# A change to a kernel

A Trainium2 kernel in raw Bass. Each change is traced through the code before it is run; then its result is given, and at the end why.

## The inputs

From the reference program:

~~~python
D_MODEL = 1024
BATCH = 1
SEQ = 512
DEPTH = 2
DEC_BATCH = 8
DEC_SEQ = 4
PAST_LEN = 4096
PAGE_SIZE = 128
ML_HEADS = 4
ML_DK = 64
ML_DV = 64
ML_W = ML_HEADS * ML_DV
GD_HEADS = 4
GD_DK = 128
GD_DV = 128
GD_KW = GD_HEADS * GD_DK
GD_VW = GD_HEADS * GD_DV
GD_CONV = 4
GD_CONV_CH = 2 * GD_KW + GD_VW
HG_HEADS = 4
HG_DK = 64
HG_DV = 64
HG_W = HG_HEADS * HG_DV
MIX_W = ML_W + GD_VW + HG_W
D_FF = -(-8 * D_MODEL // (3 * 256)) * 256
CHUNK = 64
EPS = 1e-6
NEG = -1e30
IN_SIZES = (ML_HEADS * ML_DK, ML_HEADS * ML_DK, ML_W, ML_W, ML_HEADS, ML_HEADS,
            GD_KW, GD_KW, GD_VW, GD_VW, GD_HEADS, GD_HEADS,
            HG_HEADS * HG_DK, HG_HEADS * HG_DK, HG_W, HG_W)
IN_WIDTH = sum(IN_SIZES)
kernel_name = 'hymba_style_mlstm_gdn_hgrn2_step'
_drawn_inputs = setup_inputs
def setup_inputs(seed: int = 0) -> dict:
    key = jax.random.key(seed)
    ks = jax.random.split(key, 24)
    f32 = jnp.float32
    def nrm(k, shape, scale):
        return jax.random.normal(k, shape, f32) * scale
    dt = jnp.exp(jax.random.uniform(ks[14], (DEPTH, GD_HEADS), f32, math.log(1e-3), math.log(0.1)))
    return {
        'x_prompt': nrm(ks[0], (BATCH, SEQ, D_MODEL), 1.0),
        'x_sample': nrm(ks[1], (DEC_BATCH, DEC_SEQ, D_MODEL), 1.0),
        'state_mlstm_C': nrm(ks[2], (DEPTH, DEC_BATCH, ML_HEADS, ML_DK, ML_DV), 0.1),
        'state_mlstm_n': jnp.abs(nrm(ks[3], (DEPTH, DEC_BATCH, ML_HEADS, ML_DK), 0.1)),
        'state_mlstm_m': nrm(ks[4], (DEPTH, DEC_BATCH, ML_HEADS), 0.5),
        'state_gdn_S': nrm(ks[5], (DEPTH, DEC_BATCH, GD_HEADS, GD_DK, GD_DV), 0.1),
        'state_gdn_conv': nrm(ks[6], (DEPTH, DEC_BATCH, GD_CONV - 1, GD_CONV_CH), 1.0),
        'state_hgrn_S': nrm(ks[7], (DEPTH, DEC_BATCH, HG_HEADS, HG_DK, HG_DV), 0.3),
        'norm1_w': 1.0 + nrm(ks[8], (DEPTH, D_MODEL), 0.02),
        'w_in': nrm(ks[9], (DEPTH, D_MODEL, IN_WIDTH), D_MODEL ** -0.5),
        'ml_i_bias': nrm(ks[10], (DEPTH, ML_HEADS), 0.1),
        'ml_f_bias': 3.0 + 3.0 * jax.random.uniform(ks[11], (DEPTH, ML_HEADS), f32),
        'ml_norm_w': 1.0 + nrm(ks[12], (DEPTH, ML_DV), 0.02),
        'gd_conv_w': nrm(ks[13], (DEPTH, GD_CONV, GD_CONV_CH), GD_CONV ** -0.5),
        'gd_A_log': jnp.log(jax.random.uniform(ks[15], (DEPTH, GD_HEADS), f32, 1.0, 16.0)),
        'gd_dt_bias': dt + jnp.log(-jnp.expm1(-dt)),
        'gd_norm_w': 1.0 + nrm(ks[16], (DEPTH, GD_DV), 0.02),
        'hg_lower_bounds': nrm(ks[17], (DEPTH, HG_HEADS * HG_DK), 0.1),
        'hg_norm_w': 1.0 + nrm(ks[18], (DEPTH, HG_DV), 0.02),
        'w_out': nrm(ks[19], (DEPTH, MIX_W, D_MODEL), MIX_W ** -0.5),
        'norm2_w': 1.0 + nrm(ks[20], (DEPTH, D_MODEL), 0.02),
        'w_gate_up': nrm(ks[21], (DEPTH, D_MODEL, 2 * D_FF), D_MODEL ** -0.5),
        'w_down': nrm(ks[22], (DEPTH, D_FF, D_MODEL), D_FF ** -0.5),
        'final_norm_w': 1.0 + nrm(ks[23], (D_MODEL,), 0.02),
    }
def setup_inputs(seed=0):
    import zlib
    import numpy as np
    out = dict(_drawn_inputs(seed))
    spreads = {}
    factors = {'ml_norm_w': 13.414,
     'gd_norm_w': 12.957,
     'hg_norm_w': 7.52,
     'norm2_w': 2.942,
     'final_norm_w': 8.462}
    for name, (base, spread) in spreads.items():
        noise = np.random.default_rng([zlib.crc32(name.encode()), seed]).standard_normal(out[name].shape)
        drawn = base * np.exp(spread * noise) if base else spread * noise
        out[name] = __import__('jax').numpy.asarray(drawn.astype(out[name].dtype))
    for name, factor in factors.items():
        out[name] = (out[name] * factor).astype(out[name].dtype)
    return out
~~~

## The kernel

This version passes the check below. Parts that the changes do not touch are left out, as marked.

~~~python
from contextlib import ExitStack, contextmanager
import numpy as np
import concourse.bass as bass
from concourse import mybir
F32 = mybir.dt.float32
F32R = mybir.dt.float32r
ALU = mybir.AluOpType
ACT = mybir.ActivationFunctionType
AX = mybir.AxisListType
P = 128
D, SEQ, DEPTH, NSEQ, DSEQ = 1024, 512, 2, 8, 4
SAMP = NSEQ * DSEQ
# ... lines 13 to 15 left out
H = 4
DKM, DKG, DKH = 64, 128, 64
# ... lines 18 to 30 left out
I2, OG2 = 0, 256
# ... lines 32 to 36 left out
def constants():
# ... lines 38 to 57 left out
    b, tt = np.meshgrid(np.arange(NSEQ), np.arange(k), indexing="ij")
# ... lines 59 to 70 left out
    sig = Signals(nc)
# ... lines 72 to 76 left out
def bc(ap, *shape):
    return ap.broadcast_to(list(shape))
def tile_rows(i):
    return SAMP if i == NT - 1 else P
class Memory:
    def __init__(self, nc, stack, const_at, n_const):
# ... lines 83 to 88 left out
        self.bank = [stack.enter_context(nc.psum_tensor(f"bank{i}", [P, 512], F32)) for i in range(8)]
# ... lines 90 to 120 left out
        self.S_hg = self.take(2, 1, DKH)
# ... lines 122 to 142 left out
    def take(self, *shape):
        ap = self.view(self.top, *shape)
        self.top += int(np.prod(shape))
        assert self.top <= self.words
        return ap
# ... lines 148 to 154 left out
def setup_phase(nc, m, d):
# ... lines 156 to 160 left out
    with phase(nc) as (sig, block):
        @block.sync
        def _(sp):
# ... lines 164 to 171 left out
        def _(pool):
            pool.memset(m.tokp[:, NT - 1], 0.0)
        @block.tensor
        def _(pe):
# ... lines 176 to 192 left out
        def _(dve):
# ... lines 194 to 215 left out
        def _(act):
# ... lines 217 to 235 left out
        self.sig, self.raw, self.highs, self.lows = sig, raw, high, low
# ... lines 237 to 277 left out
    for half in range(2):
# ... lines 279 to 281 left out
    for half in range(2):
# ... lines 283 to 286 left out
    act.activation(rstd, rstd, ACT.Exp, scale=-0.5).then_inc(sig["rstd"], 1)
class Moving:
    def __init__(self, sig, made, high, low):
        self.sig, self.made, self.highs, self.lows = sig, made, high, low
    def high(self, act, k, wait=True):
        if wait:
            act.wait_ge(self.sig["h_made"], k + 1)
        act.copy(self.highs[:, k], self.made[:, k]).then_inc(self.sig["h_high"], 1)
# ... lines 295 to 298 left out
def norm_apply(dve, m, sig, h, w, rstd, behind, base=0):
    dve.wait_ge(sig["rstd"], 1)
    for k in range(KT + 1):
        if k < KT:
            dve.scalar_tensor_tensor(out=h.made[:, k], in0=m.x[:, k], scalar=w[:, k:k + 1], in1=rstd,
                                     op0=ALU.mult, op1=ALU.mult).then_inc(sig["h_made"], 1)
# ... lines 305 to 307 left out
def feature_group(pe, m, sig, slabs, h, n, g, h_base=None):
# ... lines 309 to 323 left out
def input_phase(nc, m, d, l):
# ... lines 325 to 341 left out
    FLAT = ((1, GD_G, 520), (0, ML_VO, 520), (2, HG_IG, 512))
# ... lines 343 to 355 left out
    with parts, phase(nc) as (sig, block):
# ... lines 357 to 361 left out
        def _(sp):
# ... lines 363 to 373 left out
            for key, name, n in (("ibias", "ml_i_bias", 4), ("fbias", "ml_f_bias", 4), ("negA", "gd_A_log", 4),
                                 ("dtb", "gd_dt_bias", 4), ("mlw", "ml_norm_w", 64), ("hgw", "hg_norm_w", 64),
                                 ("gdw", "gd_norm_w", 128)):
                sp.dma_start(rows[key], bc(d[name][one, :], P, n)).then_inc(sig["small_loaded"], 16)
# ... lines 378 to 383 left out
        def _(pe):
# ... lines 385 to 424 left out
        def evacuate(eng, copy, mine):
            read = sig[("first_banks_read", "last_banks_read")[mine]]
            def features(g, prompt, sample):
                for t in (2 * mine, 2 * mine + 1):
                    eng.wait_ge(sig["bank_done"], 8 * g + 2 * t + 1)
                    copy(prompt(t)[:, 0:HALF], m.bank[2 * t][:, 0:HALF]).then_inc(read, 1)
                    eng.wait_ge(sig["bank_done"], 8 * g + 2 * t + 2)
                    copy(prompt(t)[:, HALF:SEQ], m.bank[2 * t + 1][:, 0:SEQ - HALF])
                    copy(sample(t), m.bank[2 * t + 1][:, SEQ - HALF:HALF]).then_inc(read, 1)
# ... lines 434 to 447 left out
        def stream(eng, split, copy, mine, convolve, norm, behind):
# ... lines 449 to 469 left out
            def others():
# ... lines 471 to 473 left out
                for u, (kind, what) in enumerate(units, FIRST):
# ... lines 475 to 478 left out
                    place, _, width = FLAT[n]
# ... lines 480 to 490 left out
        def _(act):
# ... lines 492 to 495 left out
            def norm(u, a):
# ... lines 497 to 500 left out
                for half in range(2) if a >= 0 else ():
                    act.wait_ge(sig["first_banks_read"], 2 * (u // 4 * 2) + 4 + half + 1)
                    act.activation(norm_sq[half], norm_sq[half], ACT.Exp, scale=-0.5).then_inc(sig["inverse_norm"], 1)
# ... lines 504 to 547 left out
        def _(dve):
            def copy(o, i):
                if len(o.shape) == 3:
                    i = i.rearrange("p (b n) -> p b n", b=NSEQ)
                return dve.tensor_copy(o, i)
            def convolve(t):
# ... lines 554 to 556 left out
                for tap in range(CONV):
                    src, w = m.gdF[:, t, tap:tap + SEQ], taps[:, tap, t:t + 1]
                    if tap == 0:
                        dve.tensor_scalar(acc[b], src, w, None, ALU.mult).then_inc(sig[f"conv{b}"], 1)
                    else:
                        dve.wait_ge(sig[f"conv{b}"], t // 2 * 4 + tap)
                        dve.scalar_tensor_tensor(out=acc[b], in0=src, scalar=w, in1=acc[b],
                                                 op0=ALU.mult, op1=ALU.add).then_inc(sig[f"conv{b}"], 1)
            def norm(u, a):
                for half in range(2) if a >= 0 else ():
# ... lines 567 to 569 left out
                    dve.scalar_tensor_tensor(out=x, in0=x, scalar=DKG ** -0.5 if t < H else 1.0, in1=norm_sq[half],
                                             op0=ALU.mult, op1=ALU.mult).then_inc(sig["normed"], 1)
# ... lines 572 to 595 left out
        def _(pool):
# ... lines 597 to 604 left out
            for j in range(CONV):
# ... lines 606 to 609 left out
                pool.tensor_tensor(dst, m.gdS[:, :, :, j:j + DSEQ], wj, ALU.mult).then_inc(sig["tap_scaled"], 1)
                if j > 0:
# ... lines 612 to 614 left out
                    pool.tensor_tensor(sacc, sacc, stmp, ALU.add).then_inc(sig["tap_added"], 1)
# ... lines 616 to 620 left out
def prep_phase(nc, m, d, l):
# ... lines 622 to 628 left out
    with phase(nc) as (sig, block):
        @block.sync
        def _(sp):
# ... lines 632 to 638 left out
        def _(pe):
# ... lines 640 to 644 left out
        def _(pool):
# ... lines 646 to 654 left out
        def _(dve):
# ... lines 656 to 658 left out
            dve.tensor_tensor(fy[:, :, 0:4], t0[:, :, 0, F0:F0 + 4], bc(rows["fbias"].unsqueeze(1), P, NT, 4),
                              ALU.add).then_inc(sig["fy_ready"], 1)
            dve.tensor_tensor(fy[:, :, 4:8], t0[:, :, 1, A1:A1 + 4], bc(rows["dtb"].unsqueeze(1), P, NT, 4),
                              ALU.add).then_inc(sig["fy_ready"], 1)
# ... lines 663 to 676 left out
            dve.tensor_scalar(rows["negA"], rows["negA"], -1.0, None, ALU.mult).then_inc(sig["rates_negated"], 1)
# ... lines 678 to 680 left out
            dve.tensor_tensor(pos, pos, ab[:, :, 4:8], ALU.add).then_inc(sig["softplus"], 1)
# ... lines 682 to 685 left out
        def _(act):
# ... lines 687 to 692 left out
            act.activation(ab, ab, ACT.Exp, scale=-1.0).then_inc(sig["fy_ln"], 1)
            act.wait_ge(sig["fy_ln"], 1)
            act.activation(ab, ab, ACT.Ln, bias=1.0).then_inc(sig["fy_ln"], 1)
def sample_states(m):
    m.top = m.gdF_at
    st = {"S_gd": m.take(H, NSEQ, DKG), "C_ml": m.take(2, NSEQ, DKM + 1), "S_hg": m.take(2, NSEQ, DKH),
# ... lines 699 to 712 left out
        half, pair = slice(64 * (h % 2), 64 * (h % 2) + 64), h // 2
# ... lines 714 to 718 left out
def store_states(sp, m, d, l, st, who, last_m, sig):
    one = bass.ds(l, 1)
    for h in range(H):
        half, pair = slice(64 * (h % 2), 64 * (h % 2) + 64), h // 2
        sp.dma_start(d[who + "_S"][one, :, h].rearrange("o b k v -> k (o b) v"), st["S_gd"][:, h]
                     ).then_inc(sig["state_stored"], 16)
        sp.dma_start(d[who + "_C"][one, :, h].rearrange("o b k v -> k (o b) v"),
                     st["C_ml"][half, pair, :, 0:DKM]).then_inc(sig["state_stored"], 16)
        sp.dma_start(d[who + "_n"][one, :, h].rearrange("o b (k x) -> k (o b) x", x=1),
                     st["C_ml"][half, pair, :, DKM:]).then_inc(sig["state_stored"], 16)
# ... lines 729 to 732 left out
HALVES = tuple((odd, slice(64 * odd, 64 * odd + 64)) for odd in range(2))
def chunk_phase(nc, m, st, nseq, c, d=None, l=None, prompt=None):
    sample = c is None
    L = DSEQ if sample else P
    T = nseq * L
# ... lines 738 to 750 left out
    def heads(ap, n=None):
        return ap.rearrange("p (h n) -> p h n", h=H)
# ... lines 753 to 769 left out
    sqk, r = spot(0, T), spot(0, DKG)
    sqq, u = spot(1, T), spot(1, DKG)
    p1 = spot(2, T)
    ug, og = spot(3, T), m.view(first + 3 * H * DKG, H * DKG)
    Dg, kdec = spot(4, T), spot(4, DKG)
# ... lines 775 to 777 left out
    hk, bH, hlf, hkd, mk = (m.take(2, T) for _ in range(5))
    hkdT, mks = (m.take(2 * P), m.take(2 * P)) if sample else \
        (a.rearrange("p x t -> p (x t)") for a in (hkd, mk))
    lev = m.take(nl, 2, T)
    lk = [m.take(2, T) for _ in range(2)]
    hacc, htmp = t4(), [t4(), t4()]
    hms, hog = m.take(4), m.take(H * DKH)
    vext = m.take(H, DKM + 1)
    ua, ma, M, mW = t4(), t4(), t4(), t4()
    wexp = t4()
    bcol, acol, gend, emt, den, mms, kw = (m.take(12 if i == 0 else 4) for i in range(7))
    mog = m.take(H * DKM)
    m_sq = m.take(H * DKM) if sample else hlf.rearrange("p x t -> p (x t)")
    lbm, lbn = m.take(2), m.take(2)
    mix = m.take(MIX) if sample else m.view(at, MIX)
# ... lines 793 to 799 stand in the diff
        seqrow = m.c("seq_of_row", T)
    else:
        kx, qx, hqx, mqx = kd, qd, hqe, mqw
    M0, M1, H0, H1, G0, G1, G2, G3 = m.bank
    if sample:
        gt = lambda a, z: m.gdC[:, a:z, :]
        mlF, hgF = (lambda a, z: m.mlF[:, a:z, SEQ:]), (lambda a, z: m.hgF[:, a:z, SEQ:])
        tk = lambda g, a, z: m.tokp[0:T, tile, g, a:z]
        gates_src = m.gates[0:T, tile, :]
        hTc = m.hT[:, :, SEQ:]
    else:
# ... lines 811 to 813 left out
        tk = lambda g, a, z: m.tokp[:, bass.ds(c, 1), g, a:z].rearrange("p o n -> p (o n)")
# ... lines 815 to 819 left out
    pair_of = lambda h: (slice(64 * (h % 2), 64 * (h % 2) + 64), h // 2)
    def flat(ap):
        return ap.rearrange("p h t -> p (h t)")
    def seqs(ap):
        return ap.rearrange("p x (b j) -> p x b j", b=nseq)
    mcol = m.mcol_s if sample else m.mcol
    with phase(nc) as (sig, block):
        if sample:
            @block.sync
            def _(sp):
# ... lines 830 to 833 left out
        def _(act):
            def rstd(ms, n, ready, name):
                act.wait_ge(sig[ready], H)
                act.activation(ms, ms, ACT.Ln, scale=1.0 / n, bias=EPS).then_inc(sig[name], 1)
                act.wait_ge(sig[name], 1)
                act.activation(ms, ms, ACT.Exp, scale=-0.5).then_inc(sig[name], 1)
# ... lines 840 to 843 left out
            def norm(i):
# ... lines 845 to 848 left out
                act.activation(flat(sq), flat(sq), ACT.Exp, scale=-0.5).then_inc(sig["norm_ready"], 1)
            act.copy(gates[0:T, :], gates_src).then_inc(sig["gates_taken"], 1)
# ... lines 851 to 853 left out
            else:
                act.copy(kn, gt(4, 8)).then_inc(sig["gd_kn"], 1)
# ... lines 856 to 860 left out
            act.activation(EA[0:T], EA[0:T], ACT.Exp, scale=-1.0).then_inc(sig["gd_EA"], 1)
# ... lines 862 to 870 left out
            for odd, half in HALVES:
                act.copy(hq[half, odd::2, :], hgF(0, 2)[half]).then_inc(sig["hg_q"], 1)
            act.wait_ge(sig["ml_arows"], 1)
            act.copy(flat(ma), M0[:, 0:W]).then_inc(sig["ml_a_taken"], 1)
            act.wait_ge(sig["gd_X0"], 1)
            act.copy(flat(X[0:T]), G2[0:T, 0:W]).then_inc(sig["X_ready"], 1)
            act.mul(mk, mlF(2, 4), DKM ** -0.5).then_inc(sig["ml_k"], 1)
            for odd, half in HALVES:
                act.copy(mq[half, odd::2, :], mlF(0, 2)[half]).then_inc(sig["ml_q"], 1)
            def inverse(lv):
                if lv > 1:
                    act.wait_ge(sig["X_turned"], lv - 1)
                    act.copy(flat(Y[0:T]), G2[0:T, 0:W]).then_inc(sig["Y_taken"], 1)
                act.wait_ge(sig["inv_p1"], lv)
                act.copy(flat(p1[0:T]), G0[0:T, 0:W]).then_inc(sig["inv_p1_taken"], 1)
            def hg_decays():
# ... lines 887 to 889 left out
                act.activation(bH, bH, ACT.Exp).then_inc(sig["hg_eb"], 1)
                act.activation(hkd, hkd, ACT.Exp, scale=-1.0).then_inc(sig["hg_ekd"], 1)
                act.mul(vS, gt(8, 12), -1.0).then_inc(sig["v_taken"], 1)
            def decayed_keys():
                act.wait_ge(sig["k_turned"], 1)
                act.wait_ge(sig["gd_kfac"], 1)
                for h in range(H):
                    act.activation(kdec[0:T, h], G3[0:T, h * DKG:(h + 1) * DKG], ACT.Copy, scale=kfac[0:T, h:h + 1]
                                   ).then_inc(sig["gd_kdec"], 1)
            def ml_weights():
                act.wait_ge(sig["ml_D"], 2)
                act.activation(mW[0:T], mW[0:T], ACT.Exp, scale=-1.0).then_inc(sig["ml_E"], 1)
                act.wait_ge(sig["ml_wD"], 1)
                act.activation(wexp, wexp, ACT.Exp, scale=-1.0).then_inc(sig["ml_wexp"], 1)
            inverse(1)
            hg_decays()
            if nl > 2:
# ... lines 907 to 912 stand in the diff
            act.activation(kw[0:T], kw[0:T], ACT.Exp).then_inc(sig["ml_kw"], 1)
            act.wait_ge(sig["ml_mt"], 1)
# ... lines 915 to 920 stand in the diff
            head_squares(heads(m_sq[0:T, :]), heads(mog[0:T, :]), mms[0:T], "ml")
            rstd(mms[0:T], DKM, "ml_ms", "ml_rstd")
            act.wait_ge(sig["gd_o"], 1)
            head_squares(heads(og[0:T, :]), heads(G2[0:T, :]), msg[0:T], "gd")
            rstd(msg[0:T], DKG, "gd_ms", "gd_rstd")
            act.wait_ge(sig["hg_o"], 1)
            head_squares(heads(hog[0:T, :]), heads(H0[0:T, 0:H * DKH]), hms[0:T], "hg")
            rstd(hms[0:T], DKH, "hg_ms", "hg_rstd")
            act.wait_ge(sig["mix_turned"], 1)
            act.copy(hTc[:, 2:6, :], M1[:, 0:W].rearrange("p (k t) -> p k t", k=4))
        @block.gpsimd
        def _(pool):
            def mul(out, a, b):
                return pool.tensor_tensor(out, a, b, ALU.mult)
            def blocks(lv):
# ... lines 936 to 938 left out
                mul(AM[lv % 2][0:T], A[0:T], over_heads(low(lv))).then_inc(sig["AM_ready"], 1)
# ... lines 940 to 943 left out
            mul(ug[0:T], over_heads(upto), per_head(gg, T)).then_inc(sig["gd_ug"], 1)
            pool.wait_ge(sig["ml_acol"], 1)
            mul(ua[0:T], over_heads(ident), per_head(acol[0:T], T)).then_inc(sig["ml_ua_ready"], 1)
            pool.wait_ge(sig["gd_EB"], 1)
            mul(EB[0:T], EB[0:T], over_heads(upto)).then_inc(sig["gd_EBm"], 1)
# ... lines 949 to 951 left out
            pool.tensor_copy(vext[0:T, :, 0:DKM], heads(tk(0, V0, V0 + H * DKM))).then_inc(sig["ml_v"], 1)
            pool.memset(vext[0:T, :, DKM:], 1.0).then_inc(sig["ml_v"], 1)
            if sample:
                pool.wait_ge(sig["ml_v"], 2)
            pool.wait_ge(sig["gd_edb"], 1)
            pool.wait_ge(sig["gd_kn"], 1)
            mul(kd, kn, edb).then_inc(sig["gd_kd"], 1)
            if sample:
                pool.wait_ge(sig["gd_qn"], 1)
            mul(qd, qn, edb).then_inc(sig["gd_qd"], 1)
            if sample:
                pool.wait_ge(sig["gd_kd"], 1)
                pool.wait_ge(sig["gd_qd"], 1)
                for h in range(H):
                    mul(kx[:, h], bc(kd[:, h].unsqueeze(1), P, nseq, T), seqcol)
                    x = mul(qx[:, h], bc(qd[:, h].unsqueeze(1), P, nseq, T), seqcol)
                x.then_inc(sig["gd_x"], 1)
                pool.wait_ge(sig["gd_x"], 1)
            def ml_mask():
                pool.wait_ge(sig["ml_E"], 1)
                mul(mW[0:T], mW[0:T], over_heads(upto)).then_inc(sig["ml_W"], 1)
            for s in range(1, nl + 1):
# ... lines 974 to 978 left out
                pool.tensor_tensor(hacc[0:T], hacc[0:T], htmp[s % 2][0:T], ALU.add).then_inc(sig["hg_sum"], 1)
                if s == 2:
                    ml_mask()
            if sample:
                pool.wait_ge(sig["ml_W"], 1)
                pool.wait_ge(sig["hg_qe"], 2)
                pool.wait_ge(sig["ml_qw"], 2)
                for j in range(H):
# ... lines 987 to 1003 stand in the diff
                return dve.tensor_tensor(out, a, b, op)
            def mul(out, a, b):
                return dve.tensor_tensor(out, a, b, ALU.mult)
            dve.tensor_scalar(lbm, m.lbl, -1.0, 1.0, ALU.mult, ALU.add).then_inc(sig["lb_rest"], 1)
            dve.tensor_scalar(lbn, m.lbl, 1.0, None, ALU.subtract).then_inc(sig["lb_rest"], 1)
            dve.wait_ge(sig["lb_rest"], 2)
            for j in range(2):
                z = hgF(2 + j, 3 + j).rearrange("p a t -> p (a t)")
                dve.tensor_scalar(hlf[:, j], z, lbm[:, j:j + 1], m.lbl[:, j:j + 1], ALU.mult, ALU.add
# ... lines 1013 to 1019 left out
            tt(acol[0:T], li, bcol[0:T, 0:4], ALU.subtract).then_inc(sig["ml_acol"], 1)
            dve.tensor_scalar(nbeta[0:T], beta, -1.0, None, ALU.mult).then_inc(sig["nbeta"], 1)
            dve.wait_ge(sig["gd_dcols"], 1)
            dve.tensor_copy(dcol[0:T, 0:8], G3[0:T, 0:8]).then_inc(sig["dcol_taken"], 1)
            for j in range(2):
                z = hgF(2 + j, 3 + j).rearrange("p a t -> p (a t)")
                dve.tensor_scalar(hk[:, j], z, lbn[:, j:j + 1], lbm[:, j:j + 1], ALU.mult, ALU.add
                                  ).then_inc(sig["hg_k"], 1)
            dve.wait_ge(sig["dcol_taken"], 1)
            tt(ddc[0:T], dcol[0:T, 4:8], dcol[0:T, 0:4], ALU.subtract).then_inc(sig["gd_dd"], 1)
            if sample:
                dve.wait_ge(sig["norm_ready"], 1)
                mul(kn, gt(4, 8), sqk).then_inc(sig["gd_kn"], 1)
# ... lines 1033 to 1039 left out
            if sample:
                dve.tensor_copy(seqs(bH)[:, :, :, 0], seqs(hlf)[:, :, :, 0]).then_inc(sig["hg_b"], 1)
# ... lines 1042 to 1051 left out
            for h in range(H):
                dve.scalar_tensor_tensor(out=A[0:T, h], in0=G0[0:T, h * T:(h + 1) * T], scalar=beta[:, h:h + 1],
                                         in1=EA[0:T, h], op0=ALU.mult, op1=ALU.mult).then_inc(sig["gd_A"], 1)
            dve.wait_ge(sig["gd_A"], H)
            mul(Dg[0:T], A[0:T], over_heads(low(0))).then_inc(sig["gd_A0"], 1)
            dve.wait_ge(sig["gd_A0"], 1)
            tt(Y[0:T], over_heads(ident), Dg[0:T], ALU.subtract).then_inc(sig["Y_ready"], 1)
# ... lines 1059 to 1062 left out
            dve.wait_ge(sig["hg_b"], L if sample else 2)
            for lv in range(nl):
                if lv == nl // 2:
                    dve.wait_ge(sig["gd_kq"], 1)
                    dve.wait_ge(sig["gd_EBm"], 1)
                    mul(EB[0:T], heads(G1[0:T, 0:W]), EB[0:T]).then_inc(sig["gd_att"], 1)
# ... lines 1069 to 1072 left out
                tt(o[:, :, :, 0:n // 2], mid, v[:, :, :, 0:n // 2], ALU.subtract).then_inc(sig["lev"], 1)
                tt(o[:, :, :, n // 2:], v[:, :, :, n // 2:], mid, ALU.subtract).then_inc(sig["lev"], 1)
# ... lines 1075 to 1077 left out
            def ml_maxima():
                dve.wait_ge(sig["ml_a_taken"], 1)
                if sample:
                    dve.wait_ge(sig["m_loaded"], 16)
                    tt(seqs(M)[:, :, :, 0], seqs(ma)[:, :, :, 0], mp, ALU.max).then_inc(sig["ml_M"], 1)
# ... lines 1083 to 1091 left out
                tt(mW[0:T], M[0:T], per_head(acol[0:T], T), ALU.subtract).then_inc(sig["ml_D"], 1)
                dve.wait_ge(sig["ml_D"], 1)
                dve.tensor_scalar(mW[0:T], mW[0:T], 0.0, None, ALU.max).then_inc(sig["ml_D"], 1)
                tt(seqs(wexp), seqs(M), bc(mp.unsqueeze(3), P, H, nseq, L), ALU.subtract).then_inc(sig["ml_wD"], 1)
            def ml_columns():
                last_M = M[:, :, T - 1]
                if sample:
                    mul(ma[0:T], M[0:T], over_heads(endsel)).then_inc(sig["ml_pick"], 1)
                    dve.wait_ge(sig["ml_pick"], 1)
                    dve.tensor_reduce(gend[0:T], ma[0:T], AX.X, ALU.add).then_inc(sig["ml_pick"], 1)
                    dve.wait_ge(sig["ml_pick"], 2)
                    last_M = gend[0:T]
                tt(kw[0:T], acol[0:T], last_M, ALU.subtract).then_inc(sig["ml_kwD"], 1)
                dve.wait_ge(sig["ml_Mcols"], 1)
                tt(mcol[0:T, :], M1[0:T, 16:20], bcol[0:T, 0:4], ALU.add).then_inc(sig["ml_mt"], 1)
                if not sample:
                    dve.wait_ge(sig["ml_wD"], 1)
                    tt(mp.rearrange("p h b -> p (h b)"), bcol[:, 8:12], last_M, ALU.add).then_inc(sig["m_next"], 1)
            def hg_decayed():
                dve.wait_ge(sig["hg_eb"], 1)
                for odd, half in HALVES:
                    mul(hqe[half, odd::2, :], hq[half, odd::2, :], bH[half]).then_inc(sig["hg_qe"], 1)
                dve.wait_ge(sig["hg_ekd"], 1)
                mul(hkd, hk, hkd).then_inc(sig["hg_kd"], 1)
            def ml_decayed():
                dve.wait_ge(sig["ml_wexp"], 1)
                for odd, half in HALVES:
                    mul(mqw[half, odd::2, :], mq[half, odd::2, :], wexp[half, odd::2, :]).then_inc(sig["ml_qw"], 1)
            def ml_scores():
                dve.wait_ge(sig["ml_scores"], 1)
                dve.wait_ge(sig["ml_W"], 1)
                mul(mW[0:T], heads(M0[0:T, 0:W]), mW[0:T]).then_inc(sig["ml_P"], 1)
            def delta_targets():
                dve.wait_ge(sig["gd_kS"], 1)
                mul(r[0:T], heads(G3[0:T, :]), per_head(nbeta[0:T], DKG)).then_inc(sig["gd_r"], 1)
            def ml_keys():
                dve.wait_ge(sig["ml_k_turned"], 1)
                dve.wait_ge(sig["ml_kw"], 1)
                mul(heads(mks[0:T, :]), heads(M0[0:T, 0:2 * P]), per_head(kw[0:T], DKM)).then_inc(sig["ml_ks"], 1)
            def inverse(lv):
                dve.wait_ge(sig["inv_p2"], lv)
                tt(X[0:T], X[0:T], heads(G1[0:T, 0:W]), ALU.subtract).then_inc(sig["X_ready"], 1)
# ... lines 1134 to 1140 left out
            def level_operands(lv):
# ... lines 1142 to 1144 left out
                for odd, half in HALVES:
                    mul(lq[lv % 2][half, odd::2, :], hq[half, odd::2, :], lev[half, lv]).then_inc(sig["lq"], 1)
                mul(lk[lv % 2], hk, lev[:, lv]).then_inc(sig["lq"], 1)
            masked(0)
            if sample:
                dve.wait_ge(sig["n_turned"], 1)
                dve.tensor_copy(st["C_ml"][:, :, :, DKM:],
                                H1[:, 0:2 * NSEQ].rearrange("p (b j x) -> p j b x", j=2, x=1)).then_inc(sig["n_placed"], 1)
# ... lines 1153 to 1192 left out
            num = M1[0:T, 0:H * (DKM + 1)].rearrange("p (h n) -> p h n", h=H)
            dve.tensor_copy(den[0:T], num[:, :, DKM]).then_inc(sig["ml_den"], 1)
            dve.wait_ge(sig["ml_den"], 1)
            dve.scalar_tensor_tensor(out=den[0:T], in0=den[0:T], scalar=-1.0, in1=den[0:T], op0=ALU.mult, op1=ALU.max
# ... lines 1197 to 1199 left out
            tt(den[0:T], den[0:T], emt[0:T], ALU.max).then_inc(sig["ml_den"], 1)
# ... lines 1201 to 1203 left out
            og4 = heads(tk(0, O0, O0 + H * DKM))
            for h in range(H):
                dve.scalar_tensor_tensor(out=heads(mog[0:T, :])[:, h], in0=num[:, h, 0:DKM], scalar=den[0:T, h:h + 1],
                                         in1=og4[:, h], op0=ALU.mult, op1=ALU.mult).then_inc(sig["ml_h"], 1)
            C = st["C_ml"]
            if not sample:
                dve.wait_ge(sig["ml_delta"], 1)
                for h in range(H):
                    half, j = pair_of(h)
                    dve.scalar_tensor_tensor(out=C[half, j, 0], in0=C[half, j, 0], scalar=wexp[half, h, T - 1:T],
# ... lines 1214 to 1248 stand in the diff
                    e = seqs(edb)[:, h, :, L - 1]
                    mul(st["S_gd"][:, h], st["S_gd"][:, h], bc(e.unsqueeze(2), P, nseq, DKG)
                        ).then_inc(sig["gd_decayed"], 1)
                S = st["S_gd"]
                for h in range(H):
                    dve.wait_ge(sig["gd_decayed"], h + 1)
                    for q in range(2):
                        i = 2 * h + q
                        dve.wait_ge(sig["gd_delta"], i + 1)
                        tt(S[:, h, 4 * q:4 * q + 4], S[:, h, 4 * q:4 * q + 4],
# ... lines 1259 to 1268 stand in the diff
                dve.wait_ge(sig[name + "_rstd"], 2)
                for h in range(H):
                    dve.scalar_tensor_tensor(out=out[:, h], in0=src[:, h], scalar=ms[0:T, h:h + 1], in1=weight(h),
                                             op0=ALU.mult, op1=ALU.mult).then_inc(sig["mix"], 1)
            normed(heads(mix[0:T, 0:H * DKM]), heads(mog[0:T, :]), mms, lambda h: rows["mlw"][0:T], "ml")
            gate1 = heads(tk(1, OG1, OG1 + H * DKG))
            normed(heads(mix[0:T, H * DKM:H * (DKM + DKG)]), heads(G2[0:T, :]), msg, lambda h: gate1[:, h], "gd")
            if not sample:
                hg_state()
            gate = heads(tk(2, OG2, OG2 + H * DKH))
            normed(heads(mix[0:T, H * (DKM + DKG):]), heads(H0[0:T, 0:H * DKH]), hms, lambda h: gate[:, h], "hg")
            S = st["S_gd"]
            if not sample:
                dve.wait_ge(sig["gd_delta"], 1)
                for h in range(H):
                    dve.scalar_tensor_tensor(out=S[:, h, 0], in0=S[:, h, 0], scalar=edb[:, h, T - 1:T],
                                             in1=G3[:, h * DKG:(h + 1) * DKG], op0=ALU.mult, op1=ALU.add)
            dve.wait_ge(sig["mix_turned"], 2)
            src = M0[:, 0:W].rearrange("p (k t) -> p k t", k=4)
# ... lines 1288 to 1290 left out
        def _(pe):
# ... lines 1292 to 1307 left out
            n1 = DKM + 1
# ... lines 1309 to 1318 left out
            if sample:
                pe.wait_ge(sig["squares"], 2)
                pe.matmul(G1[:, 0:W], ones, flat(sqq), start=True, stop=True).then_inc(sig["norm_sums"], 1)
# ... lines 1322 to 1324 left out
            pe.matmul(M0[:, 0:W], ones[0:T, :], flat(ua[0:T]), start=True, stop=True).then_inc(sig["ml_arows"], 1)
# ... lines 1326 to 1364 left out
            def ml_output():
                pe.wait_ge(sig["ml_P"], 1)
                pe.wait_ge(sig["ml_qw"], 2)
                pe.wait_ge(sig["ml_v"], 2)
                pe.wait_ge(sig["ml_mt"], 1)
                if sample:
                    pe.wait_ge(sig["qx_ready"], 1)
# ... lines 1372 to 1379 left out
            def delta_products():
# ... lines 1381 to 1383 left out
                if sample:
                    pe.wait_ge(sig["gd_x"], 1)
# ... lines 1386 to 1414 left out
            def hg_output():
# ... lines 1416 to 1419 left out
                for h in range(H):
                    out = H0[0:T, h * DKH:(h + 1) * DKH]
                    for b in range(nseq):
                        lhs = hqx[:, h, b] if sample else hqe[:, h]
                        pe.matmul(out, lhs, st["S_hg"][:, h // 2, b], start=(b == 0), stop=False)
                    mm = pe.matmul(out, hacc[0:T, h], tk(2, I2 + h * DKH, I2 + (h + 1) * DKH), start=False, stop=True)
                mm.then_inc(sig["hg_o"], 1)
            def delta_values():
                pe.wait_ge(sig["gd_r"], 1)
                pe.wait_ge(sig["X_ready"], nl)
                per_h(G1, DKG, lambda h: X[0:T, h], lambda h: r[0:T, h], "gd_u")
            inverse(1, 0)
            if sample:
                scores(1)
                scores(2)
                ml_products()
                ml_max_columns()
                delta_products()
                ml_key_turn()
                ml_output()
                delta_values()
# ... lines 1441 to 1455 stand in the diff
                ml_max_columns()
                inverse(3, 2)
                delta_products()
                inverse(4, 3)
                scores(4)
                inverse(5, 5)
                scores(6)
# ... lines 1463 to 1467 left out
                for h in range(H):
                    half, j = pair_of(h)
                    mm = pe.matmul(M0[:, h * n1:(h + 1) * n1], mks[0:T, j * P:(j + 1) * P], vext[0:T, h],
                                   start=True, stop=True)
                mm.then_inc(sig["ml_delta"], 1)
            pe.wait_ge(sig["gd_qd"], 1)
            pe.wait_ge(sig["u_ready"], 1)
            if nl > 2:
                pe.wait_ge(sig["Y_taken"], nl - 2)
            for h in range(H):
                out = G2[0:T, h * DKG:(h + 1) * DKG]
                for b in range(nseq):
                    lhs = qx[:, h, b] if sample else qd[:, h]
                    pe.matmul(out, lhs, st["S_gd"][:, h, b], start=(b == 0), stop=False)
                mm = pe.matmul(out, EB[0:T, h], u[0:T, h], start=False, stop=True)
            mm.then_inc(sig["gd_o"], 1)
            if sample:
# ... lines 1485 to 1495 stand in the diff
                delta_additions(range(3, 2 * H))
            else:
                hg_key_turn()
                hg_output()
            pe.wait_ge(sig["hg_kT"], 1)
            if not sample:
                for h in range(H):
                    half, j = pair_of(h)
                    mm = pe.matmul(H1[:, h * DKH:(h + 1) * DKH], hkdT[0:T, j * P:(j + 1) * P],
# ... lines 1505 to 1518 stand in the diff
            pe.wait_ge(sig["ml_h"], H)
            pe.wait_ge(sig["mix"], 2 * H)
            for k, kt in enumerate((2, 3, 4, 5)):
                mm = pe.transpose(M1[:, k * T:(k + 1) * T], mix[0:T, kt * P:(kt + 1) * P], ident)
# ... lines 1523 to 1529 stand in the diff
                mm = pe.transpose(M0[:, k * T:(k + 1) * T], mix[0:T, kt * P:(kt + 1) * P], ident)
            mm.then_inc(sig["mix_turned"], 1)
def output_phase(nc, m, d, l, st):
    one = bass.ds(l, 1)
    OUT, UP = D // 512, FF // 256
    DOWN0 = OUT + UP
    silu, rstd = m.silu, m.rstd2
# ... lines 1537 to 1551 left out
    with parts, phase(nc) as (sig, block):
# ... lines 1553 to 1560 left out
        def _(sp):
# ... lines 1562 to 1576 left out
        def _(pe):
# ... lines 1578 to 1613 left out
        def _(act):
# ... lines 1615 to 1619 left out
            def tile(e):
# ... lines 1621 to 1626 left out
                act.copy(act_parts(e % FT)[0], m.act[:, e % FT]).then_inc(sig["act_high"], 1)
# ... lines 1628 to 1668 left out
        def _(dve):
# ... lines 1670 to 1678 left out
            def add(g, j):
# ... lines 1680 to 1684 left out
            def product(g):
                for b in range(4):
# ... lines 1687 to 1689 left out
                    dve.tensor_tensor(out.rearrange("p o n -> p (o n)"), silu[:, b, :], m.bank[4 + b][:, 0:HALF],
                                      ALU.mult).then_inc(sig["last_banks_read"], 1)
# ... lines 1692 to 1726 left out
def final_phase(nc, m, d):
# ... lines 1728 to 1731 left out
    with phase(nc) as (sig, block):
        @block.sync
        def _(sp):
# ... lines 1735 to 1744 left out
        def _(pe):
# ... lines 1746 to 1766 left out
        def _(act):
# ... lines 1768 to 1772 left out
        def _(dve):
# ... lines 1774 to 1779 left out
            for k in range(KT):
                dve.scalar_tensor_tensor(out=m.hT[:, k], in0=m.x[:, k], scalar=m.colw[:, k:k + 1], in1=rstd,
                                         op0=ALU.mult, op1=ALU.mult).then_inc(sig["h_made"], 1)
            evacuate(dve, dve.tensor_copy, 1)
def build(nc, d, const_at, n_const):
    with ExitStack() as stack:
# ... lines 1786 to 1789 left out
        with nc.Fori(0, DEPTH) as l:
            input_phase(nc, m, d, l)
            with m.open_area():
# ... lines 1793 to 1796 left out
                st = sample_states(m)
# ... lines 1798 to 1825 left out
~~~

## The check

Each version is built for the chip and then run in the instruction-level simulator with its race detector on. The run must end, and the outputs must be finite and agree with the reference within bounds. A version can fail by a data race, a semaphore race, a deadlock, NaN or inf, wrong values, a read of memory that it has not written, or a refusal by the build. The simulator fills memory that was never written with NaN and refuses most reads of bytes that still belong to an earlier tile. The race detector takes semaphore waits and drains, with what follows from them, as order. Queue order serves between TensorE's matmuls and transposes, except in the row-tile case below; on another engine it does not order a compute instruction's write after an earlier compute instruction's read, whatever the distance. It also counts as data races, when nothing orders them, two engines on one PSUM bank and 32-partition quadrant, reads included; two matmuls from different row tiles of one tiling mode into one bank and quadrant; and two Pool instructions in which different Q7 cores both read or both write the same 16 partitions, the cores being counted from each operand's start partition. A wait on an engine's compute instruction covers its earlier compute instructions. Most reads of SBUF or PSUM bytes last written under another tensor's name are refused, padding included.

## Change 1, to the kernel above

~~~diff
--- before.py
+++ after.py
@@ -793,7 +793,8 @@
     if sample:
         kx, qx = m.take(H, nseq, T), m.take(H, nseq, T)
         hqx, mqx = m.take(H, nseq, T), m.take(H, nseq, T)
-        ux = [m.take(nseq, DKG) for _ in range(H)]
+        ux = m.take(nseq, H * DKG)
+        end_w = m.take(2, nseq)
         hx = m.view(m.tokp_at + 2 * nseq * DKG, H, nseq, DKH)
         vx = m.view(m.tokp_at + 2 * nseq * DKG + H * nseq * DKH, H, nseq, DKM + 1)
         seqcol = m.c("seq_of_column").rearrange("p (b t) -> p b t", b=nseq)
@@ -907,6 +908,16 @@
                 inverse(2)
             decayed_keys()
             ml_weights()
+            if sample:
+                act.wait_ge(sig["ml_wexp"], 1)
+                for odd, half in HALVES:
+                    act.copy(end_w[half], seqs(wexp)[half, odd::2, :, L - 1]).then_inc(sig["end_weights"], 1)
+                act.wait_ge(sig["ml_v"], 2)
+                act.wait_ge(sig["gd_x"], 1)
+                for b in range(nseq):
+                    act.activation(hx[0:T, :, b], heads(tk(2, I2, I2 + H * DKH)), ACT.Copy, scale=seqrow[:, b:b + 1])
+                    act.activation(vx[0:T, :, b], vext[0:T], ACT.Copy, scale=seqrow[:, b:b + 1]
+                                   ).then_inc(sig["values_spread"], 1)
             for lv in range(3, nl):
                 inverse(lv)
             act.wait_ge(sig["ml_kwD"], 1)
@@ -915,6 +926,10 @@
             act.activation(emt[0:T], mcol[0:T, :], ACT.Exp, scale=-1.0).then_inc(sig["ml_emt"], 1)
             act.wait_ge(sig["gd_u"], 1)
             act.copy(flat(u[0:T]), G1[0:T, :]).then_inc(sig["u_ready"], 1)
+            if sample:
+                for b in range(nseq):
+                    act.activation(ux[0:T, b], G1[0:T, :], ACT.Copy, scale=seqrow[:, b:b + 1]
+                                   ).then_inc(sig["u_spread"], 1)
             act.wait_ge(sig["hg_k_turned"], 1)
             act.copy(hkdT[0:T, :], H1[0:T, 0:2 * P]).then_inc(sig["hg_kT"], 1)
             act.wait_ge(sig["ml_h"], H)
@@ -987,17 +1002,6 @@
                     mul(hqx[:, j], bc(hqe[:, j].unsqueeze(1), P, nseq, T), seqcol)
                     x = mul(mqx[:, j], bc(mqw[:, j].unsqueeze(1), P, nseq, T), seqcol)
                 x.then_inc(sig["qx_ready"], 1)
-                pool.wait_ge(sig["qx_ready"], 1)
-                for h in range(H):
-                    mul(hx[0:T, h], bc(tk(2, I2 + h * DKH, I2 + (h + 1) * DKH).unsqueeze(1), T, nseq, DKH),
-                        bc(seqrow.unsqueeze(2), T, nseq, DKH))
-                    x = mul(vx[0:T, h], bc(vext[0:T, h].unsqueeze(1), T, nseq, DKM + 1),
-                            bc(seqrow.unsqueeze(2), T, nseq, DKM + 1))
-                x.then_inc(sig["values_spread"], 1)
-                pool.wait_ge(sig["u_ready"], 1)
-                for h in range(H):
-                    mul(ux[h][0:T], bc(u[0:T, h].unsqueeze(1), T, nseq, DKG),
-                        bc(seqrow.unsqueeze(2), T, nseq, DKG)).then_inc(sig["u_spread"], 1)
         @block.vector
         def _(dve):
             def tt(out, a, b, op):
@@ -1214,35 +1218,31 @@
                                              in1=M0[half, h * (DKM + 1):(h + 1) * (DKM + 1)],
                                              op0=ALU.mult, op1=ALU.add).then_inc(sig["ml_state"], 1)
             else:
-                for h in range(H):
-                    half, j = pair_of(h)
-                    e = seqs(wexp)[half, h, :, L - 1]
-                    mul(C[half, j], C[half, j], bc(e.unsqueeze(2), 64, nseq, DKM + 1)
-                        ).then_inc(sig["ml_decayed"], 1)
-                for h in range(H):
-                    half, j = pair_of(h)
-                    dve.wait_ge(sig["ml_decayed"], h + 1)
+                dve.wait_ge(sig["end_weights"], 2)
+                for j in range(2):
+                    mul(C[:, j], C[:, j], bc(end_w[:, j].unsqueeze(2), P, nseq, DKM + 1)).then_inc(sig["ml_decayed"], 1)
+                for j in range(2):
+                    dve.wait_ge(sig["ml_decayed"], j + 1)
                     for q in range(2):
-                        i = 2 * h + q
+                        i = 2 * j + q
                         dve.wait_ge(sig["ml_delta"], i + 1)
                         b = (M0, H1)[i % 2]
-                        tt(C[half, j, 4 * q:4 * q + 4], C[half, j, 4 * q:4 * q + 4],
-                           b[half, 0:4 * (DKM + 1)].rearrange("p (b n) -> p b n", b=4), ALU.add
+                        tt(C[:, j, 4 * q:4 * q + 4], C[:, j, 4 * q:4 * q + 4],
+                           b[:, 0:4 * (DKM + 1)].rearrange("p (b n) -> p b n", b=4), ALU.add
                            ).then_inc(sig["ml_state"], 1)
             def hg_state():
                 Sh = st["S_hg"]
-                for h in range(H):
+                for j in range(2) if sample else ():
+                    dve.wait_ge(sig["hg_decayed"], j + 1)
+                    dve.wait_ge(sig["hg_delta"], j + 1)
+                    tt(Sh[:, j], Sh[:, j], (H1, M0)[j][:, :].rearrange("p (b n) -> p b n", b=nseq), ALU.add
+                       ).then_inc(sig["hg_state"], 1)
+                for h in range(0 if sample else H):
                     half, j = pair_of(h)
-                    if not sample:
-                        dve.wait_ge(sig["hg_delta"], 1)
-                        dve.scalar_tensor_tensor(out=Sh[half, j, 0], in0=Sh[half, j, 0], scalar=bH[half, j, T - 1:T],
-                                                 in1=H1[half, h * DKH:(h + 1) * DKH], op0=ALU.mult, op1=ALU.add
-                                                 ).then_inc(sig["hg_state"], 1)
-                    else:
-                        dve.wait_ge(sig["hg_decayed"], h + 1)
-                        dve.wait_ge(sig["hg_delta"], h + 1)
-                        tt(Sh[half, j], Sh[half, j], (H1, M0)[h % 2][half, :].rearrange("p (b n) -> p b n", b=nseq),
-                           ALU.add).then_inc(sig["hg_state"], 1)
+                    dve.wait_ge(sig["hg_delta"], 1)
+                    dve.scalar_tensor_tensor(out=Sh[half, j, 0], in0=Sh[half, j, 0], scalar=bH[half, j, T - 1:T],
+                                             in1=H1[half, h * DKH:(h + 1) * DKH], op0=ALU.mult, op1=ALU.add
+                                             ).then_inc(sig["hg_state"], 1)
             if sample:
                 dve.wait_ge(sig["gd_o"], 1)
                 for h in range(H):
@@ -1259,10 +1259,9 @@
                            (G3, G0, G1)[i % 3][:, :].rearrange("p (b n) -> p b n", b=4), ALU.add
                            ).then_inc(sig["gd_state"], 1)
                 dve.wait_ge(sig["hg_o"], 1)
-                for h in range(H):
-                    half, j = pair_of(h)
-                    e = seqs(bH)[half, j, :, L - 1]
-                    mul(st["S_hg"][half, j], st["S_hg"][half, j], bc(e.unsqueeze(2), 64, nseq, DKH)
+                for j in range(2):
+                    e = seqs(bH)[:, j, :, L - 1]
+                    mul(st["S_hg"][:, j], st["S_hg"][:, j], bc(e.unsqueeze(2), P, nseq, DKH)
                         ).then_inc(sig["hg_decayed"], 1)
                 hg_state()
             def normed(out, src, ms, weight, name):
@@ -1441,15 +1440,16 @@
                 hg_key_turn()
                 pe.wait_ge(sig["ml_ks"], 1)
                 pe.wait_ge(sig["hg_kT"], 1)
-                pe.wait_ge(sig["values_spread"], 1)
-                for i in range(2 * H):
-                    h, q = i // 2, i % 2
-                    half, j = pair_of(h)
+                pe.wait_ge(sig["values_spread"], nseq)
+                for i in range(H):
+                    j, q = i // 2, i % 2
                     if i >= 2:
                         pe.wait_ge(sig["ml_state"], i - 1)
-                    pe.matmul((M0, H1)[i % 2][:, 0:4 * n1], mks[0:T, j * P:(j + 1) * P],
-                              vx[0:T, h, 4 * q:4 * q + 4].rearrange("p b n -> p (b n)"), start=True, stop=True
-                              ).then_inc(sig["ml_delta"], 1)
+                    for odd, half in HALVES:
+                        mm = pe.matmul((M0, H1)[i % 2][half, 0:4 * n1], mks[0:T, j * P + 64 * odd:j * P + 64 * odd + 64],
+                                       vx[0:T, 2 * j + odd, 4 * q:4 * q + 4].rearrange("p b n -> p (b n)"),
+                                       start=True, stop=True)
+                    mm.then_inc(sig["ml_delta"], 1)
             else:
                 ml_products()
                 inverse(2, 1)
@@ -1485,11 +1485,11 @@
                 def delta_additions(units):
                     for i in units:
                         h, q = i // 2, i % 2
-                        pe.wait_ge(sig["u_spread"], h + 1)
+                        pe.wait_ge(sig["u_spread"], nseq)
                         if i >= 3:
                             pe.wait_ge(sig["gd_state"], i - 2)
                         pe.matmul((G3, G0, G1)[i % 3][:, :], kdec[0:T, h],
-                                  ux[h][0:T, 4 * q:4 * q + 4].rearrange("p b n -> p (b n)"), start=True, stop=True
+                                  ux[0:T, 4 * q:4 * q + 4, h * DKG:(h + 1) * DKG], start=True, stop=True
                                   ).then_inc(sig["gd_delta"], 1)
                 delta_additions(range(3))
                 hg_output()
@@ -1505,14 +1505,12 @@
                                    tk(2, I2 + h * DKH, I2 + (h + 1) * DKH), start=True, stop=True)
                 mm.then_inc(sig["hg_delta"], 1)
             else:
-                pe.wait_ge(sig["ml_state"], 2 * H)
-                for h in range(H):
-                    half, j = pair_of(h)
-                    if h >= 2:
-                        pe.wait_ge(sig["hg_state"], h - 1)
-                    pe.matmul((H1, M0)[h % 2][:, :], hkdT[0:T, j * P:(j + 1) * P],
-                              hx[0:T, h].rearrange("p b n -> p (b n)"), start=True, stop=True
-                              ).then_inc(sig["hg_delta"], 1)
+                pe.wait_ge(sig["ml_state"], H)
+                for j in range(2):
+                    for odd, half in HALVES:
+                        mm = pe.matmul((H1, M0)[j][half, :], hkdT[0:T, j * P + 64 * odd:j * P + 64 * odd + 64],
+                                       hx[0:T, 2 * j + odd].rearrange("p b n -> p (b n)"), start=True, stop=True)
+                    mm.then_inc(sig["hg_delta"], 1)
             if not sample:
                 per_h(G3, DKG, lambda h: kdec[0:T, h], lambda h: u[0:T, h], "gd_delta", n=P)
             pe.wait_ge(sig["ml_mt"], 1)
@@ -1523,7 +1521,7 @@
             mm.then_inc(sig["mix_turned"], 1)
             pe.wait_ge(sig["mix"], 3 * H)
             if sample:
-                pe.wait_ge(sig["hg_state"], H)
+                pe.wait_ge(sig["hg_state"], 2)
             else:
                 pe.wait_ge(sig["ml_state"], H)
             for k, kt in enumerate((0, 1, 6, 7)):
~~~

### Trace

1. The hunks in order.
 - 793: the list `ux` becomes one `take(nseq, H * DKG)`; `end_w` [P, 2, 8] is new.
 - 907: ACT fills `end_w`, `hx`, `vx`; semaphores `end_weights`, `values_spread`.
 - 915: ACT fills `ux` from bank G1; `u_spread`.
 - 987: the Pool code that built `hx`, `vx`, `ux` is removed.
 - 1214: DVE decay and addition of `C_ml` by pair; banks M0, H1; `ml_decayed`, `ml_state`. `hg_state` by pair.
 - 1259: `hg_decayed` by pair.
 - 1441: PE makes `ml_delta` in two half-bank matmuls per unit.
 - 1485: `gd_delta` reads the new `ux` layout.
 - 1505: `hg_delta` in half-bank matmuls.
 - 1523: the wait on `hg_state` falls from 4 to 2.

2. Space. The old `ux` was 4 × 8 × 128 = 4096 words; the new one is 8 × 512 = 4096. `end_w` adds 16 words, 64 bytes a partition. The total cannot be formed from the printed lines. `hx` and `vx` keep their place: 2048 words from `m.tokp_at + 2048`, then 2080, ending at 6176.

3. `end_w`. `seqs(wexp)[half, odd::2, :, L - 1]` is [64, 2, 8], and index j selects head 2j + odd, the old `wexp[half, h]` with j = h // 2. `end_w[half]` is [64, 2, 8]. Is `wexp` finished? ACT itself wrote it with `ml_wexp` and now runs `act.wait_ge(sig["ml_wexp"], 1)`. The two copies increment `end_weights` to 2, and DVE waits for 2. No printed later write to `wexp` exists in the sample branch. Closed.

4. `hx` and `vx` operands. For b = 0, 3, 7 the output `hx[0:T, :, b]` is [32, 4, 64], the input `heads(tk(2, I2, I2 + 256))` is [32, 4, 64], and the scale is `seqrow[:, b:b + 1]`, a per-partition column. `vx[0:T, :, b]` and `vext[0:T]` are both [32, 4, 65]. The value equals the removed Pool product. `decayed_keys` shows the same ACT form, and the Trainium skill's ScalarE page says scale may be a per-partition pointer operand. `vext` comes from two Pool instructions, each incrementing `ml_v`; ACT waits for 2. `values_spread` reaches 8 = `nseq`, and each `hx` write precedes its counted `vx` write, so waiting for 8 covers all sixteen.

5. Can the earlier `hx` write hit something still live? Pool used to write it after `qx_ready`; ACT now writes after `ml_v`, `gd_x` and its own `ml_weights`. If `first` were `tokp_at`, spot 4 (`Dg`, `kdec`) would begin at word 4 × 512 = 2048, exactly under `hx`. But `kdec` lives until `gd_delta`, so the old Pool write would have destroyed it too; that overlay is excluded. `tk` reads tile `tile` for the sample; with 520-wide groups (3 × 520 × 4 = 6240 words for four tiles) the views end before the fifth tile. The lines that define `first` and `spot` are left out. Nothing printed shows a live buffer there.

6. Does ACT block for ever on `gd_x`? Pool reaches `gd_x` through `gates_taken`, `ml_acol`, `gd_EB`, `gd_A`, `gd_edb`, `gd_kn`, `gd_qn` and its own counts. `gd_kn` comes from DVE after `norm_ready`, an early ACT increment; the printed ACT exponential of `EA` also stands before `inverse(1)`. Pool's waits on `ml_E` and on scores come after `gd_x`. Nothing printed before `gd_x` needs an ACT instruction behind the new wait. Closed on the printed lines.

7. `ux`. PE increments `gd_u`; ACT waits, copies `u`, then for b = 0..7 writes `ux[0:T, b]` [32, 512] from `G1[0:T, :]` [32, 512]. `u_spread` ends at 8. Is G1 overwritten too early? The first G1 writer is unit i = 2, behind `pe.wait_ge(sig["u_spread"], nseq)`, which already holds at i = 0. The `gd_o` matmuls write G2. DVE reads G1 for `gd_state` only after `gd_delta` 3. No two engines meet on G1.

8. The `gd_delta` moving operand is `ux[0:T, 4 * q:4 * q + 4, h * DKG:(h + 1) * DKG]`, [32, 4, 128] with outer step 512 and unit inner step; 512 columns into a [128, 512] bank. For i = 5 (h = 2, q = 1) it takes sequences 4..7, head 2, and DVE adds G1 as (b n) to `S[:, 2, 4:8]`. The order b-major, n-minor agrees. Partition is dim 0 and later dims are element steps, which is legal. A 3-D operand against a 2-D output has equal element counts; no printed line demands equal rank.

9. `ml_delta`. For i = 0: j = 0, q = 0, bank M0. odd = 0 writes `M0[0:64, 0:260]` from `mks[0:32, 0:64]` and `vx[:, 0, 0:4]`; odd = 1 writes `M0[64:128, 0:260]` from `mks[0:32, 64:128]` and `vx[:, 1, 0:4]`. `mks` is head-major in 64s, so the heads are right. For i = 3: j = 1, q = 1, H1, columns 128:192 and 192:256, heads 2 and 3.
 Does the second `start=True` damage the first? The Trainium skill's PSUM page limits the clearing to bits in the written quadrants, and each region has one complete matmul, so no partial sum is lost. Both start at row 0, hence one row tile; outputs at partitions 0 and 64 are legal column starts on the TensorE page. Matmuls finish in program order there, so the increment on the second covers the first.

10. Counts around M0 and H1. PE at i = 2 waits `ml_state` 1, the DVE read of M0 at i = 0; at i = 3 it waits 2. DVE waits `ml_delta` 1, 2, 3, 4 and raises `ml_state` to 4. DVE's bank `(M0, H1)[i % 2]` matches. Before i = 0, `ml_ks` frees M0 and `hg_kT` frees H1. `ml_decayed` reaches 2, and each j waits j + 1. The decay of `C[:, j]` follows DVE's read of `num`, and PE's output of it has read the old state by then. Both SBUF inputs start at partition 0.

11. `hg`. PE waits `ml_state` H = 4, the new total, so M0 and H1 are both read. j = 0 fills H1 halves with heads 0 and 1; j = 1 fills M0 with heads 2 and 3; each `hg_delta` increment follows both halves. DVE's `(H1, M0)[j]` agrees. `seqs(bH)[:, j, :, L - 1]` is [128, 8], both halves at once. `hg_decayed` and `hg_state` each reach 2. `hg_decayed` comes after `hg_o`, so PE has finished reading the old state. The final transposes into M0 wait `hg_state` 2, reachable and covering the last read of M0. For prompt, `range(0 if sample else H)` keeps the old four updates and `ml_state` H is unchanged.

12. Removed waits. Pool's `u_ready` wait goes with its `ux` writes; PE keeps its own. Nothing remaining on Pool needs the second `qx_ready` wait, since its dependants are gone. PE's `hg_kT` still follows from ACT: `gd_u`, `u_ready`, eight spreads, then `hg_k_turned`, which PE supplies in `hg_key_turn` without needing `u_spread`. No cycle.

13. Weighing. The riskiest new accesses are ACT's earlier `hx`/`vx` writes, guarded by `ml_v` and `gd_x`, with the alias map partly unseen, and the G1 reads, closed by PE's wait on `u_spread` 8. All new counts, heads and shapes agree. The forecast is that the version passes; a race over an unseen alias is the main remaining doubt.

Verdict before the run: it passes the check (chance of passing: 77 in 100).

### Result

The version passed the check. It also gave the right result on a Trainium2 chip.

## Why change 1 passed

A near version failed with a data race:

~~~text
RaceCondition: Single-core race (core 0)
READ(arena7) without proper synchronization with prior op WRITE(arena7) which is Activation instruction #444, but this READ is only synchronized with Activation instructions through #435.
Prior Instruction I-4348 : ACT Activation wait:S[ml_wD]>=1 out=[dt.float32@arena7_set+7412:[[21240, 128], [1, 128]]] in=[dt.float32@arena7_set+7412:[[21240, 128], [1, 128]], 0, -1, 0] func=ActivationFunctionType.Exp  update:S[ml_wexp]++1
Current Instruction I-4349 : ACT TensorCopy out=[dt.float32@arena7_set+17308:[[21240, 64], [1, 16]]] in=[dt.float32@arena7_set+7415:[[21240, 64], [64, 2], [4, 8]]]  update:S[end_weights]++1
~~~

From that version to this one:

~~~diff
--- before.py
+++ after.py
@@ -910,4 +910,5 @@
             ml_weights()
             if sample:
+                act.wait_ge(sig["ml_wexp"], 1)
                 for odd, half in HALVES:
                     act.copy(end_w[half], seqs(wexp)[half, odd::2, :, L - 1]).then_inc(sig["end_weights"], 1)
~~~

The easiest place to break is the new copy on ACT: `act.copy(end_w[half], seqs(wexp)[half, odd::2, :, L - 1])`. The last instruction of `ml_weights()` just before it is `act.activation(wexp, wexp, ACT.Exp, scale=-1.0)`, also on ACT, and the copy reads what that writes. The line `act.wait_ge(sig["ml_wexp"], 1)` orders the two.

The near version lacked exactly that wait. Its message names the pair: I-4348 writes 128 words from +7412 and raises `ml_wexp`, and I-4349 reads from +7415, which is `wexp` at column `L - 1` = 3. ACT was then known complete only through #435, while the write is #444.

The deciding rule is the check's: waits and drains, with what follows from them, make order, and ACT's queue order alone does not order a compute instruction's read after an earlier compute instruction's write. On VectorE the Trainium skill's page reports a measured same-engine read of stale data without a semaphore, and the same for a ScalarE accumulator output used as the next op's `scale`. This exact ACT pair on a chip without the wait is not run.

In the kernel before the change DVE read `wexp` itself, so ACT had no such read.

The other new hand-offs hold by matching counts: `values_spread` and `u_spread` reach 8, `ml_state` reaches 4, and `hg_state` reaches 2.

The trace in hindsight. The forecast was right. Step 3 decided it: it asked whether `wexp` is finished and closed on `act.wait_ge(sig["ml_wexp"], 1)`, the line the near version lacked. It did not say that ACT queue order alone fails. The recounts agree: `end_w` is 64 bytes, the views end at word 6176, and `ml_state` totals 2 × 2 = 4.

Step 5 rested on left-out placement lines and on excluding an overlay because the old code would have broken. Step 6 skipped left-out ACT lines, and step 12 the left-out body of `hg_key_turn`. The pass settles the alias, the deadlock and the three-dimensional moving operand for this version.

To carry over. When a change adds an ACT instruction that reads what the preceding ACT instruction wrote, check for a wait on the writer's semaphore between them, because the check does not accept ACT's queue order.
